# A change to a kernel

A Trainium2 kernel in Tile. Each change is traced through the code before it is run; then its result is given, and at the end why.

## The inputs

From the reference program:

~~~python
D_MODEL = 1024
BATCH = 1
SEQ = 256
DEPTH = 2
CHUNK = 64
Q_BLOCK = 128
N_MEM = 256
EPS = 1e-6
NEG_INF = -1e30
ROPE_THETA = 500000.0
RET_THETA = 10000.0
RET_HEADS = 4
RET_DK = 64
RET_DV = 128
MLA_HEADS = 8
MLA_Q_RANK = 256
MLA_KV_RANK = 128
MLA_NOPE = 64
MLA_ROPE = 32
MLA_DV = 64
DIFF_HEADS = 4
DIFF_HD = 64
DIFF_ROT = DIFF_HD // 4
N_BRANCH = 3
BRANCH_WIDTH = 512
CROSS_HEADS = 4
CROSS_HD = D_MODEL // CROSS_HEADS
D_FF = 2816
IN_SPLITS = (
    RET_HEADS * RET_DK,
    RET_HEADS * RET_DK,
    RET_HEADS * RET_DV,
    RET_HEADS * RET_DV,
    MLA_Q_RANK,
    MLA_KV_RANK + MLA_ROPE,
    2 * DIFF_HEADS * DIFF_HD,
    2 * DIFF_HEADS * DIFF_HD,
    2 * DIFF_HEADS * DIFF_HD,
    N_BRANCH * D_MODEL,
)
IN_WIDTH = sum(IN_SPLITS)
D_MIX = D_MODEL
SB_HEAD_DIM = 64
SB_HEADS = (D_MIX // 2) // SB_HEAD_DIM
SB_WIDTH = SB_HEADS * SB_HEAD_DIM
SB_BLOCK = 128
GLA_HEADS = 4
GLA_DV = (D_MIX // 2) // GLA_HEADS
GLA_DK = GLA_DV // 2
GLA_RANK = 16
N_GROUPS = 4
def setup_inputs(seed=0):
    out = dict(first_inputs(seed))
    for name, value in second_inputs(seed + 1).items():
        if name != "x":
            out[name + "_2"] = value
    return out
def setup_inputs(seed=0):
    import zlib
    import numpy as np
    out = dict(_drawn_inputs(seed))
    spreads = {}
    factors = {'mla_q_norm': 6.889,
     'mla_kv_norm': 3.339,
     'b_ada_2': 3.95,
     'norm_mix_2': 8.0,
     'norm_ffn_2': 8.0,
     'b_gk_2': 8.0,
     'q_gain_2': 8.0,
     'k_gain_2': 8.0,
     'gla_gain_2': 8.0,
     'b_router_grp_2': 8.0,
     'b_router_exp_2': 8.0}
    for name, (base, spread) in spreads.items():
        noise = np.random.default_rng([zlib.crc32(name.encode()), seed]).standard_normal(out[name].shape)
        drawn = base * np.exp(spread * noise) if base else spread * noise
        out[name] = __import__('jax').numpy.asarray(drawn.astype(out[name].dtype))
    for name, factor in factors.items():
        out[name] = (out[name] * factor).astype(out[name].dtype)
    return out
~~~

## The kernel

This version passes the check below. Parts that the changes do not touch are left out, as marked.

~~~python
import math
from collections import deque
from contextlib import ExitStack, nullcontext
import numpy as np
import concourse.bacc as bacc
import concourse.bass as bass
import concourse.tile as tile
from concourse import mybir
F32 = mybir.dt.float32
F32R = mybir.dt.float32r
BF16 = mybir.dt.bfloat16
I32 = mybir.dt.int32
# ... lines 13 to 27 left out
HALVES = tuple(d // 2 for d, _ in ROPE_SETS)
NROPE = sum(HALVES)
HALF = (slice(0, 512), slice(512, 1024))
CAP = 32
SPLITS = 8
RAWS = ["raw%d" % i for i in range(4)]
PAIRS = ["pair%d" % i for i in range(2)]
RAWS2, SPLITS2 = RAWS[:3], SPLITS - 2 * len(PAIRS)
EXTRA2 = RAWS[3:] + PAIRS
ADA_UP, ADA_K, ADA_DOWN = range(1, 9), (2, 3, 4, 5), (0, 4, 9, 13)
MIX2 = ("win2", "wlr", "w_out2")
ORDERED = {mybir.EngineType.PE, mybir.EngineType.Activation, mybir.EngineType.DVE, mybir.EngineType.Pool}
# ... lines 40 to 73 left out
    same = (i[:, None] // CHUNK) == (i[None, :] // CHUNK)
# ... lines 75 to 144 left out
class Stream:
    def __init__(self, kern, keys, limit=None):
        self.kern, self.keys = kern, list(keys)
        self.raws, self.ready = [], deque()
        self.free, self.tags = deque(RAWS), []
        self.slots, self.used, self.pair = deque(["hl"] * SPLITS2 + PAIRS), deque(), None
# ... lines 151 to 154 left out
    def load(self, limit=None):
        while len(self.raws) < len(self.keys) and len(self.raws) != limit:
            name, index, _ = self.keys[len(self.raws)]
# ... lines 158 to 163 left out
    def slot(self, i):
# ... lines 165 to 168 left out
        name, index, _ = self.keys[i]
        few = name in MIX2 and (name != "win2" or index[1] > 1)
        tag = next((t for t in self.slots if not few or t == "hl"), None)
        if tag is None:
            return None
        self.slots.remove(tag)
# ... lines 175 to 177 left out
        tile = self.kern.rawp.tile([128, 2048], F32R, tag=tag, name="pair")
# ... lines 179 to 181 left out
    def pump(self, n=SPLITS):
        while n and self.emitted < len(self.items):
            i, c0, w = self.items[self.emitted]
            if i >= len(self.raws):
                return
            place = self.slot(i)
            if place is None:
                return
            last = self.emitted + 1 == len(self.items) or self.items[self.emitted + 1][0] != i
            self.ready.append((i, self.kern.split(place, self.raws[i], c0, w, self.keys[i][2] and self.emitted % 2)))
            self.emitted += 1
            if last:
                self.taken(i)
            n -= 1
    def take(self, name, index):
        self.pump()
# ... lines 198 to 200 left out
    def release(self):
        tag = self.used.popleft()
        if tag:
            self.slots.append(tag)
    def raw(self, name, index):
# ... lines 206 to 210 left out
class Kernel:
# ... lines 212 to 215 left out
    def pool(self, name, bufs=1, **kw):
        return self.ctx.enter_context(self.tc.tile_pool(name=name, bufs=bufs, **kw))
# ... lines 218 to 223 left out
    def load(self, ap, tag, cut=False):
        raw = self.rawp.tile([128, 2048], F32, tag=tag, name="raw")
        if ap.shape[0] == 256:
            self.nc.sync.dma_start(raw.rearrange("p (b n) -> p b n", b=2), ap.rearrange("(b p) n -> p b n", b=2))
            return raw
        n = ap.shape[-1]
        for c in (slice(0, n // 2), slice(n // 2, n)) if cut else (slice(0, n),):
            self.nc.sync.dma_start(raw[:, c], ap[:, c])
        return raw
    def split(self, place, raw, c0, n, pool=False):
        nc = self.nc
        hi, lo = place[:, :n], place[:, 512:512 + n]
        nc.scalar.activation(hi, raw[:, c0:c0 + n], AF.Copy)
        eng = nc.gpsimd if pool else nc.vector
        eng.tensor_tensor(out=lo, in0=raw[:, c0:c0 + n], in1=hi.bitcast(F32), op=ALU.subtract)
        return hi, lo
    def hilo(self, hi, lo, src):
        self.nc.scalar.activation(hi, src, AF.Copy)
        self.nc.vector.tensor_sub(lo, src, hi.bitcast(F32))
    def mm3(self, out, x, w, start, stop):
        (xh, xl), (wh, wl) = x, w
        te = self.nc.tensor
        te.matmul(out, xh, wh, start=start, stop=False)
        te.matmul(out, xh, wl, start=False, stop=False)
        te.matmul(out, xl, wh, start=False, stop=stop)
# ... lines 249 to 266 left out
    def need(self, flag):
        for _ in range(1000):
# ... lines 269 to 274 left out
    def drain(self):
        for _ in range(1000):
# ... lines 277 to 282 left out
    def dense(self, keys, kt, n, lhs, outs, mid=None):
        total = len(keys) * kt
        for i, key in enumerate(keys):
            for s in range(kt):
                k = i * kt + s
                w = self.st.take(*key)
                for t in range(2):
                    self.mm3(outs[t][:, :n], lhs(k, t), w, k == 0, k == total - 1)
                self.st.release()
# ... lines 292 to 294 left out
    def staggered(self, keys, lhs):
        outs = self.mm("first")
        parts = []
        te = self.nc.tensor
        def run(t):
            for k0 in (0, 4):
                if t == 0:
                    parts.extend(self.st.take(*keys[k0 // 4]) for _ in range(4))
# ... lines 303 to 305 left out
                for k in range(k0, k0 + 4):
                    te.matmul(outs[t], lhs(k, t)[1], parts[k][0], start=False, stop=(k == 7))
                    if t == 1:
                        self.st.release()
                        self.st.pump(1)
        return outs, run
    def dense_out(self, keys, lhs, tail, closing=None, mid=(), ada=None):
        ys = [self.mm("y%d" % t) for t in range(2)]
# ... lines 314 to 316 left out
        for k, c in items[:head]:
            xs = [lhs(k, t) for t in range(2)]
            w = self.st.take(*keys[k // 2])
            for t in range(2):
                self.mm3(ys[t][c], xs[t], w, k == 0, k == total - 1)
            self.st.release()
# ... lines 323 to 325 left out
        xs = {(k, t): lhs(k, t) for k, _ in items[head:] for t in range(2)}
# ... lines 327 to 329 left out
        parts = [(k, c, self.st.take(*keys[k // 2])) for k, c in items[head:]]
        for c in range(2):
            for k, cc, w in parts:
                if cc == c:
                    self.mm3(ys[0][c], xs[k, 0], w, k == 0, k == total - 1)
        def rest(n, pump=0):
            for k, c, w in parts[:n]:
                self.mm3(ys[1][c], xs[k, 1], w, k == 0, k == total - 1)
                self.st.release()
            del parts[:n]
            self.st.pump(pump)
        return ys, rest
# ... lines 342 to 350 left out
        g = self.gainp.tile([128, 1024], F32, tag="gain", name="gain")
# ... lines 352 to 356 left out
    def to_fm_g(self, src, dst, nk):
        for k0 in range(0, nk, 4):
# ... lines 359 to 364 left out
            self.hilo(dst[0][:, k0:k0 + w, :], dst[1][:, k0:k0 + w, :], v)
            yield 0.5
    def to_fm(self, src, dst, nk):
        for _ in self.to_fm_g(src, dst, nk):
            pass
# ... lines 370 to 379 left out
    def A1(self, name):
        return self.A(name).rearrange("p a b -> p (a b)")
    def post_load(self, post):
        if post is None:
            return None
        if post[0] == "norm":
            return self.gain(post[1])
        return self.mod(*post[1:])
# ... lines 388 to 394 left out
    def add_post(self, y, t, post, g, u, junk):
        nc, x = self.nc, self.x[t]
        if post[0] == "gate":
            for i, c in enumerate(HALF):
                nc.vector.tensor_mul(u[:, c], y[i], g[:, c])
            yield
            for i, c in enumerate(HALF):
                nc.vector.tensor_add(x[:, c], x[:, c], u[:, c])
            yield
            return
        ms = self.small.tile([128, 2], F32, tag="ms", name="ms")
        rs = self.small.tile([128, 1], F32, tag="r", name="rs")
        f = 2.0 if post[2] else 1.0
        for i, c in enumerate(HALF):
            self.square_sum(ms[:, i:i + 1], y[i], D / f ** 2, junk[:, c])
            if i == 0:
                nc.vector.tensor_mul(u[:, c], y[i], g[:, c])
        self.rstd2(rs, ms, EPS * f ** 2)
        nc.vector.tensor_mul(u[:, HALF[1]], y[1], g[:, HALF[1]])
        yield
        for c in HALF:
            nc.vector.scalar_tensor_tensor(x[:, c], u[:, c], rs, x[:, c], op0=ALU.mult, op1=ALU.add)
        yield
    def pre_norm(self, x, g, sh, junk, h):
# ... lines 419 to 421 left out
        for i, c in enumerate(HALF):
# ... lines 423 to 426 left out
        if sh is not None:
            nc.vector.tensor_mul(h[:, HALF[1]], x[:, HALF[1]], g[:, HALF[1]])
        for c in HALF:
# ... lines 430 to 433 left out
    def boundary(self, ys, rest, post, gp, gn, first=None, filler=None):
        tiles = [(self.A1("u"), self.A1("h")) for t in range(2)]
        hT = self.new_h() if gn is not None else None
        posts = [self.add_post(ys[t], t, post, gp, *tiles[t]) if ys is not None else iter((0, 0)) for t in range(2)]
# ... lines 438 to 453 left out
        rest = rest or (lambda n, pump=0: None)
# ... lines 455 to 463 left out
        self.st.pump(2)
# ... lines 465 to 471 left out
    def finish(self, keys, lhs, post, pre, closing=None, mid=(), ada=None, tail=SPLITS, experts=False, **kw):
        gp = self.post_load(post)
# ... lines 474 to 476 left out
        ys, rest = self.dense_out(keys, lhs, tail, closing, mid, ada)
        if experts:
            return self.into_experts(ys, rest, gp, gn)
        return self.boundary(ys, rest, post, gp, gn, **kw)
    def setup(self):
        nc, a = self.nc, self.a
        self.queues, self.ready, self.clock, self.flags = (deque(), deque()), [0, 0], 0.0, set()
# ... lines 484 to 490 left out
        self.rawp = self.pool("raw")
# ... lines 492 to 496 left out
        for c in HALF:
# ... lines 498 to 502 left out
    def open_splits(self, keys, limit=None):
        self.hl_ctx = ExitStack()
        self.hlp = self.hl_ctx.enter_context(self.tc.tile_pool(name="hl", bufs=SPLITS - 2 * len(PAIRS), side="right"))
        if keys:
            self.st = Stream(self, keys, limit)
    def close_splits(self):
        self.hl_ctx.close()
    def setup_rope(self):
# ... lines 511 to 515 left out
        with self.tc.tile_pool(name="ropew", bufs=1) as wp:
            mrow = self.A1("mrow")[0:1, 0:256]
# ... lines 518 to 567 left out
    def ffn(self, l, which, hT, ps, pre, first):
# ... lines 569 to 571 left out
        with tc.tile_pool(name="ffn", bufs=1) as fp:
# ... lines 573 to 576 left out
            def act_T(j, act, ah, al):
# ... lines 578 to 582 left out
                self.hilo(ah, al, tp.rearrange("p (a b) -> p a b", a=2))
# ... lines 584 to 604 left out
    def rope(self, x, heads, si, rot, tmpp):
        nc = self.nc
        half = rot // 2
        o = sum(HALVES[:si])
        c = self.cos[:, :, o:o + half].unsqueeze(2).to_broadcast([128, 2, heads, half])
        s = self.sin[:, :, o:o + half].unsqueeze(2).to_broadcast([128, 2, heads, half])
        x1, x2 = x[:, :, :, 0:half], x[:, :, :, half:rot]
        t1, t2 = (tmpp.tile([128, 512], F32, tag="rt", name="rt")[:, :2 * heads * half].rearrange(
            "p (t h d) -> p t h d", t=2, h=heads) for _ in range(2))
# ... lines 614 to 637 left out
    def transposes(self, dst, blocks, rows=128):
        for _ in self.transposes_g(dst, blocks, rows):
            pass
# ... lines 641 to 645 left out
        te = self.nc.tensor
# ... lines 647 to 672 left out
        te = self.nc.tensor
# ... lines 674 to 697 left out
    def mix(self, l, hT, ps, pre):
# ... lines 699 to 704 left out
        with ExitStack() as es:
# ... lines 706 to 760 left out
            for half in range(2):
                ps = self.mm("mq%d" % half)
                for k in range(2):
                    w = self.st.take("wq_b", (l, 0))
                    for t in range(2):
                        self.mm3(ps[t][:, :384], lat(k, t), w, k == 0, k == 1)
                    self.st.release()
                dst = qtm[:, :, half * 4:(half + 1) * 4, :]
# ... lines 769 to 786 left out
            for half in range(2):
                pk = self.mm("mkv%d" % half)
                w = self.st.take("wkv_b", (l, 0))
                for t in range(2):
                    self.mm3(pk[t], lat(2, t), w, True, True)
                self.st.release()
                for t in range(2):
                    v = pk[t].rearrange("p (h d) -> p h d", h=4)
                    nc.scalar.activation(ktm[:, t, half * 4:half * 4 + 4, 0:64], v[:, :, 0:64], AF.Copy)
                    nc.vector.tensor_copy(
                        vm[:, t].rearrange("p (h d) -> p h d", h=8)[:, half * 4:half * 4 + 4, :], v[:, :, 64:128])
# ... lines 798 to 803 left out
            def latent_pairs():
                last = None
                for hp in range(5):
# ... lines 807 to 820 left out
                    if hp:
# ... lines 822 to 830 left out
                        self.hilo(mh[:, hp - 1, :], ml[:, hp - 1, :], o[:, :256])
# ... lines 832 to 933 left out
            for n, name in enumerate(("latent", "diff", "ret")):
                Gs = []
                for c in range(2):
                    ps = projection(6 + 2 * n + c, "gate")
# ... lines 938 to 974 left out
    def cross(self, l, fin, pre, first):
# ... lines 976 to 978 left out
        with ExitStack() as es:
# ... lines 980 to 985 left out
            def memory():
                for t in range(2):
                    m, mn = self.A1("m"), self.A1("mn")
# ... lines 989 to 1023 left out
            def heads(hs):
                last = None
                for h in list(hs) + [None]:
# ... lines 1027 to 1055 left out
                    if last is not None:
# ... lines 1057 to 1064 left out
                        for t in range(2):
                            self.hilo(ot[t][0][:, 2 * h0:2 * h0 + 2, :], ot[t][1][:, 2 * h0:2 * h0 + 2, :],
# ... lines 1067 to 1095 left out
    def ada_step(self, l, i, k, fp):
        nc = self.nc
        gain = {1: "n_mix2", 4: "n_ffn2"}.get(i)
# ... lines 1099 to 1120 left out
        def run(j):
            n, raw = self.st.raw(*self.ada_key(l, i, k)[:2])
            b, c = j // 2, HALF[j % 2]
            w, act = raw[:, b * 1024 + c.start:b * 1024 + c.stop], self.cact[:, 2 * k + b:2 * k + b + 1]
# ... lines 1125 to 1132 left out
            if j == 3:
                self.st.taken(n)
# ... lines 1135 to 1139 left out
    def setup_block2(self):
# ... lines 1141 to 1144 left out
        masks = self.A1("masks")[:, 0:384].rearrange("p (a b) -> p a b", a=3)
# ... lines 1146 to 1148 left out
        self.down = self.misc[:, 38:46]
# ... lines 1150 to 1175 left out
    def mix2(self, l, hT, ps, pre):
        nc, a, tc = self.nc, self.a, self.tc
        te, A, hfull = nc.tensor, self.A, self.hfull
# ... lines 1179 to 1185 left out
        self.rawc = self.moe_ctx.enter_context(tc.tile_pool(name="rawc", bufs=1))
        self.ahead = []
        def fetch(*places):
            for place in places:
                chunk = self.expert_load(l, len(self.ahead), place)()
                self.ahead.append((place, lambda chunk=chunk: chunk))
        fetch((self.rawc, "raw"), *[(self.rawp, tag) for tag in EXTRA2])
# ... lines 1193 to 1240 left out
        wlh, wll = self.st.take("wlr", (l,))
# ... lines 1242 to 1247 left out
        self.st.release()
# ... lines 1249 to 1291 left out
        def stick(pairs):
            ps = w = None
            for hp in list(pairs) + [None]:
                if w is not None:
# ... lines 1296 to 1302 left out
                    self.hilo(oh[:, last, :], ol[:, last, :], o[:, 0:256])
# ... lines 1304 to 1341 left out
        def linear():
# ... lines 1343 to 1357 left out
            S = self.A1("S")[:, 0:768].rearrange("p (a b c) -> p a b c", a=2, b=3)
# ... lines 1359 to 1436 left out
        def closing():
            es.close()
            self.rawa = self.moe_ctx.enter_context(tc.tile_pool(name="rawa", bufs=3))
        out = self.finish([("w_out2", (l, i)) for i in range(4)], lo, ("gate", l, 2), pre, closing=closing, experts=True,
# ... lines 1441 to 1443 left out
    def halves(self):
        return [self.A1("raw"), self.A1("raw")]
    def expert_load(self, l, i, pool):
        q, k = divmod(i, 12)
        ap = self.a["w_gu"][l, q, k] if k < 8 else self.a["w_dn"][l, q, k - 8]
        def run():
            if callable(pool):
                raws = pool()
                for j, raw in enumerate(raws):
                    self.nc.sync.dma_start(raw, ap[:, j * 1024:(j + 1) * 1024])
                return lambda e: raws[e // 2][:, e % 2 * 512:(e % 2 + 1) * 512]
            raw = pool[0].tile([128, 2048], F32, tag=pool[1], name="raw")
            self.nc.sync.dma_start(raw, ap)
            return lambda e: raw[:, e * 512:(e + 1) * 512]
        return run
    def spread(self, l, pre):
        ids = [(l, 5)] + ([] if pre is None else [(pre[1], pre[2] + 1), (pre[1], pre[2])])
        rows = self.A1("rows")
        for j, (m, i) in enumerate(ids):
            self.nc.sync.dma_start(rows[j:j + 1, :], self.mod_dram[m:m + 1, i * D:(i + 1) * D])
        self.vectors = []
        n = len(ids)
        for j in range(n):
            g = self.gainp.tile([128, 1024], F32, tag="gain", name="vector")
            for i, c in enumerate(HALF):
                ps = self.bank("vector")
                self.nc.tensor.matmul(ps, self.ident[0:n, j:j + 1].to_broadcast([n, 128]), rows[0:n, c], start=True, stop=True)
                self.copy(g[:, c], ps)
            self.vectors.append(g)
    def router_bias(self, i):
        nc, te, l = self.nc, self.nc.tensor, self.layer
        work = self.A1("rb")
        rows, sh, total = work[0:8, 0:128], work[:, 128:136], work[:, 136:172]
        terms = work[:, 172:460].rearrange("p (k e) -> p k e", k=8)
        nc.sync.dma_start(rows, self.mod_dram[l, i * D:(i + 1) * D].rearrange("(k p) -> k p", p=128))
        yield 8
        tp = self.tp("shT")
        te.transpose(tp[:, 0:8], rows, self.ident[0:8, 0:8])
        nc.vector.tensor_copy(sh, tp[:, 0:8])
        nc.gpsimd.tensor_tensor(out=terms, in0=self.wr.rearrange("p (k e) -> p k e", k=8),
                                in1=sh.unsqueeze(2).to_broadcast([128, 8, 36]), op=ALU.mult)
        yield 3
        nc.vector.reduce_sum(total, terms.rearrange("p k e -> p e k"), AX.X)
        yield 2
        tp = self.tp("rbias")
        te.matmul(tp[:, 0:36], self.ones, total, start=True, stop=True)
        self.rbias = self.small.tile([128, 36], F32, tag="rbias", name="rbias", bufs=1)
        nc.vector.tensor_add(self.rbias, tp[:, 0:36], self.br)
        yield 0
    def into_experts(self, ys, rest, gate, gn):
        nc, x = self.nc, self.x
        gain, sh = gn
        tiles = [(self.A1("u"), self.A1("h")) for t in range(2)]
        self.router = self.mm("router")
        ms = [self.small.tile([128, 2], F32, tag="ms", name="ms") for t in range(2)]
        self.rs = [self.small.tile([128, 1], F32, tag="rse%d" % t, name="rs", bufs=1) for t in range(2)]
        hT = [self.A("hT").rearrange("p a (k t) -> p (a k) t", k=4) for t in range(2)]
        def add(t):
            (u, h), pool = tiles[t], nc.gpsimd
            a, b = HALF
            for i in (0, 1):
                nc.vector.tensor_mul(u[:, HALF[i]], ys[t][i], gate[:, HALF[i]])
            later, now = (nc.vector, pool) if t == 0 else (pool, nc.vector)
            later.tensor_tensor(out=x[t][:, b], in0=x[t][:, b], in1=u[:, b], op=ALU.add)
            nc.vector.tensor_add(x[t][:, a], x[t][:, a], u[:, a])
            nc.vector.tensor_mul(h[:, a], x[t][:, a], gain[:, a])
            now.tensor_tensor(out=h[:, b], in0=x[t][:, b], in1=gain[:, b], op=ALU.mult)
            self.square_sum(ms[t][:, 0:1], x[t][:, a], D, u[:, a])
        def logits(t, i, scalar):
            tp = self.tp("hT")
            for j in range(4):
                k = 4 * i + j
                nc.tensor.transpose(tp[:, j * 128:(j + 1) * 128], tiles[t][1][:, k * 128:(k + 1) * 128], self.ident)
            v = tp.rearrange("p (a b) -> p a b", a=4)
            if scalar:
                nc.scalar.activation(hT[t][:, 4 * i:4 * i + 4, :], v, AF.Copy)
            else:
                nc.vector.tensor_copy(hT[t][:, 4 * i:4 * i + 4, :], v)
            yield
            for k in range(4 * i, 4 * i + 4):
                nc.tensor.matmul(self.router[t][:, 0:36], hT[t][:, k, :], self.wr[:, k * 36:(k + 1) * 36],
                                 start=(k == 0), stop=(k == 7))
            yield
        def scaled(t):
            u, h = tiles[t]
            for c in HALF:
                nc.scalar.activation(u[:, c], h[:, c], AF.Copy, scale=self.rs[t])
                nc.gpsimd.tensor_tensor(out=u[:, c], in0=u[:, c], in1=sh[:, c], op=ALU.add)
            return u
        L = self.small.tile([128, 2, 36], F32, tag="L", name="L", bufs=1)
        def scale_logits(t):
            nc.vector.scalar_tensor_tensor(L[:, t, :], self.router[t][:, 0:36], self.rs[t], self.rbias,
                                           op0=ALU.mult, op1=ALU.add)
        add(0)
        self.square_sum(ms[0][:, 1:2], x[0][:, HALF[1]], D, tiles[0][0][:, HALF[1]])
        rest(8)
        a, b = logits(0, 0, True), logits(0, 1, True)
        next(a), next(b), next(a), next(b)
        add(1)
        self.rstd2(self.rs[0], ms[0])
        a, b = logits(1, 0, True), logits(1, 1, False)
        next(a)
        self.square_sum(ms[1][:, 1:2], x[1][:, HALF[1]], D, tiles[1][0][:, HALF[1]])
        self.rstd2(self.rs[1], ms[1])
        next(b), next(a), next(b)
# ... lines 1549 to 1554 stand in the diff
        with self.moe_ctx as es:
# ... lines 1556 to 1562 stand in the diff
            m1, m2, e2, w1, comb = T1("m1"), T1("m2"), T1("e2"), T1("w1"), T1("comb", 32)
            with tc.manual_schedule(engines=ORDERED):
                gl = L[:, :, 0:4]
                el = L[:, :, 4:36].rearrange("p t (g e) -> p t g e", g=4)
                gmax, gfirst, goh = T1("gmax"), T1("gfirst"), T1("goh", 4)
                ve.reduce_max(gmax, gl, AX.X)
                ve.tensor_tensor(out=goh, in0=gl, in1=gmax.unsqueeze(2).to_broadcast([128, 2, 4]), op=ALU.is_ge)
                ve.tensor_sub(ge, gl, gmax.unsqueeze(2).to_broadcast([128, 2, 4]))
                nc.scalar.activation(ge, ge, AF.Exp)
                ve.tensor_mul(goh, goh, self.down[:, 0:4].unsqueeze(1).to_broadcast([128, 2, 4]))
                ve.reduce_max(gfirst, goh, AX.X)
                ve.tensor_tensor(out=goh, in0=goh, in1=gfirst.unsqueeze(2).to_broadcast([128, 2, 4]), op=ALU.is_equal)
                se, sl = T1("se", 4, 8), T1("sl", 8)
                ve.tensor_mul(se, el, goh.unsqueeze(3).to_broadcast([128, 2, 4, 8]))
                ve.reduce_sum(sl, se.rearrange("p t g e -> p t e g"), AX.X)
                work, cnt = r2.tile([128, 8, 128], F32, tag="xg", name="work", bufs=2), T1("cnt", 8)
                gt, ge2 = [work[:, i, :].rearrange("p (t a b) -> p t a b", t=2, a=8) for i in range(2)]
                va = sl.unsqueeze(2).to_broadcast([128, 2, 8, 8])
                vb = sl.unsqueeze(3).to_broadcast([128, 2, 8, 8])
                ve.tensor_tensor(out=ge2, in0=va, in1=vb, op=ALU.is_ge)
                ve.tensor_tensor(out=gt, in0=va, in1=vb, op=ALU.is_gt)
                ve.tensor_mul(ge2, ge2, self.misc[:, 46:110].rearrange("p (a b) -> p a b", a=8).unsqueeze(1)
                              .to_broadcast([128, 2, 8, 8]))
                ve.tensor_max(gt, gt, ge2)
                ve.reduce_sum(cnt, gt, AX.X)
                selb = sm.tile([128, 2, 32], BF16, name="selb")
                gb = goh.unsqueeze(3).to_broadcast([128, 2, 4, 8])
                for t in range(2):
                    ve.scalar_tensor_tensor(selb[:, t, :].rearrange("p (g e) -> p g e", g=4),
                                            cnt[:, t, :].unsqueeze(1).to_broadcast([128, 4, 8]), 1.5, gb[:, t],
                                            op0=ALU.is_lt, op1=ALU.mult)
                count = self.tp("rank")
                te.matmul(count[:, 0:32], self.beforeb, selb[:, 0, :], start=True, stop=True)
                te.matmul(count[:, 32:64], self.onesb, selb[:, 0, :], start=True, stop=False)
                te.matmul(count[:, 32:64], self.beforeb, selb[:, 1, :], start=False, stop=True)
                te.matmul(count[:, 64:96], self.onesb, selb[:, 0, :], start=True, stop=False)
                te.matmul(count[:, 64:96], self.onesb, selb[:, 1, :], start=False, stop=True)
                rank, cmax, cint = T1("rank", 32), sm.tile([128, 1], F32, name="cmax"), sm.tile([128, 1], I32, name="cint")
                ve.tensor_scalar(rank, selb, -4096.0, 4096.0, op0=ALU.mult, op1=ALU.add)
                ve.tensor_add(rank, rank, count[:, 0:64].rearrange("p (t e) -> p t e", t=2))
            def weights():
                ve.reduce_sum(gs, ge, AX.X)
                ve.reciprocal(gs, gs)
                ve.tensor_scalar(o1, cnt, 0.5, None, op0=ALU.is_lt)
                ve.scalar_tensor_tensor(o2, cnt, 1.5, o1, op0=ALU.is_lt, op1=ALU.subtract)
                ve.reduce_max(m1, sl, AX.X)
                ve.tensor_mul(v2, o2, sl)
                ve.reduce_sum(m2, v2, AX.X)
                ve.tensor_sub(e2, m2, m1)
                nc.scalar.activation(e2, e2, AF.Exp)
                ve.tensor_scalar_add(w1, e2, 1.0)
                ve.reciprocal(w1, w1)
                ve.tensor_mul(w1, w1, gs)
                ve.tensor_mul(e2, e2, w1)
                ve.tensor_mul(o1, o1, w1.unsqueeze(2).to_broadcast([128, 2, 8]))
                ve.tensor_mul(o2, o2, e2.unsqueeze(2).to_broadcast([128, 2, 8]))
                ve.tensor_add(o1, o1, o2)
                ve.tensor_mul(comb.rearrange("p t (g e) -> p t g e", g=4), gb, o1.unsqueeze(2).to_broadcast([128, 2, 4, 8]))
            gain = lambda: self.gainp.tile([128, 1024], F32, tag="gain", name="raw")
            vectors = [lambda: [gain(), gain()], lambda: [self.A1("raw"), gain()]]
            free = [(self.rawp, tag) for tag in RAWS2]
            ring = [(self.rawa, "raw")] * 3 + [(rawb, "raw")] * 3
            def one_round(ahead):
                order = [load for _, load in ahead]
                if ahead:
                    places = deque(free + ring + vectors)
# ... lines 1629 to 1635 stand in the diff
                    place = places.popleft()
                    if len(order) < 24 or place not in vectors:
                        order.append(self.expert_load(l, len(order), place))
                def expert():
                    return order.pop(0)()
                P = [self.A1("P%d" % t) for t in range(2)]
                def places(e0, n):
                    for t in range(2):
                        ve.tensor_tensor(out=P[t].rearrange("p (e c) -> p e c", c=CAP)[:, e0:e0 + n, :],
                                         in0=rank[:, t, e0:e0 + n].unsqueeze(2).to_broadcast([128, n, CAP]),
                                         in1=self.misc[:, 2:2 + CAP].unsqueeze(1).to_broadcast([128, n, CAP]),
                                         op=ALU.is_equal)
                def gather(q, cuts=((0, 4), (4, 8)), xg=None):
                    if xg is None:
                        xg = r2.tile([128, 8, 128], F32, tag="xg", name="xg", bufs=2)
                    for k0, k1 in cuts:
                        ps = self.bank("gather")
                        for k in range(k0, k1):
                            for t in range(2):
                                te.matmul(ps[:, (k - k0) * 128:(k - k0 + 1) * 128], hm[t][:, k * 128:(k + 1) * 128],
                                          P[t][:, q * 128:(q + 1) * 128], start=(t == 0), stop=(t == 1))
                        v = ps[:, 0:(k1 - k0) * 128].rearrange("p (b s) -> p b s", b=k1 - k0)
                        if k0 < 4:
                            nc.scalar.activation(xg[:, k0:k1, :], v, AF.Copy)
                        else:
                            ve.tensor_copy(xg[:, k0:k1, :], v)
                    return xg
                def gate_up(q, k):
                    w = expert()
                    for e in range(4):
                        te.matmul(gu[32 * e:32 * e + 32, :], xg[:, k, 32 * e:32 * e + 32], w(e),
                                  start=(k == 0), stop=(k == 7))
                ys = [self.mm("ymoe%d" % t) for t in range(2)]
                gu = self.tp("gu")
                with tc.manual_schedule(engines=ORDERED) if ahead else nullcontext():
                    places(0, 4)
                    xg = gather(0, {0: ((0, 1), (1, 2)), 1: ((2, 4),), 3: ((4, 8),)}[0])
                    for k in range(8):
                        if k and k in {0: ((0, 1), (1, 2)), 1: ((2, 4),), 3: ((4, 8),)}:
                            gather(0, {0: ((0, 1), (1, 2)), 1: ((2, 4),), 3: ((4, 8),)}[k], xg)
                        gate_up(0, k)
                        if k == 0:
                            for e0, n in ((4, 4), (8, 8), (16, 8), (24, 8)):
                                places(e0, n)
                            if ahead:
                                weights()
                                ve.reduce_max(cmax, count[:, 64:96], AX.X)
                                ve.tensor_copy(cint, cmax)
                        if k == 7:
                            comb_tp = self.tp("comb")
                            for i in range(8):
                                for t in range(2):
                                    te.matmul(comb_tp[:, i * 4:(i + 1) * 4], P[t][:, i * 128:(i + 1) * 128],
                                              comb[:, t, i * 4:(i + 1) * 4], start=(t == 0), stop=(t == 1))
                            cw, cs = r2.tile([128, 8, 4], F32, name="cw"), r2.tile([128, 8], F32, name="cs")
                            ve.tensor_mul(cw, comb_tp[:, 0:32].rearrange("p (q e) -> p q e", q=8),
                                          self.misc[:, 34:38].unsqueeze(1).to_broadcast([128, 8, 4]))
                            ve.reduce_sum(cs, cw, AX.X)
                for q in range(8):
                    if q:
                        gu = self.tp("gu")
                        for k in range(8):
                            gate_up(q, k)
                    if q == 4 and ahead:
                        self.spread(l, pre)
                    if q < 7:
                        xg = gather(q + 1)
                    sil = r2.tile([128, 256], F32, tag="sil", name="sil", bufs=1)
                    nc.scalar.activation(sil, gu[:, 0:256], AF.Silu)
                    ve.scalar_tensor_tensor(sil, sil, cs[:, q:q + 1], gu[:, 256:512], op0=ALU.mult, op1=ALU.mult)
                    tp = self.tp("actT")
                    for f in range(2):
                        te.transpose(tp[:, f * 128:(f + 1) * 128], sil[:, f * 128:(f + 1) * 128], self.ident)
                    for t in range(2):
                        te.transpose(tp[:, 256 + t * 128:256 + (t + 1) * 128],
                                     P[t][:, q * 128:(q + 1) * 128], self.ident)
                    aT = r2.tile([128, 2, 128], F32, tag="aT", name="aT", bufs=1)
                    PT = r2.tile([128, 2, 128], F32R, tag="PT", name="PT", bufs=1)
                    ve.tensor_copy(aT, tp[:, 0:256].rearrange("p (f s) -> p f s", f=2))
# ... lines 1715 to 1734 stand in the diff
                        nc.sync.dma_start(self.out[t * 128:(t + 1) * 128, c], self.x[t][:, c])
            one_round(self.ahead)
            if pre is None:
                store()
# ... lines 1739 to 1744 stand in the diff
                    ve.tensor_scalar_add(rank, rank, -float(CAP))
                    one_round([])
                if pre is None:
                    store()
        if pre is None:
            return None
        gn = self.vectors[1:]
        self.open_splits(None)
        with tc.manual_schedule(engines=ORDERED):
            self.st.load()
            return self.boundary(None, lambda n, pump=0: self.st.pump({1: 0, 2: 0, 4: 4}[n]), None, None, gn,
                                 first=[("win2", (1, 0)), ("win2", (1, 1))])
    def body(self):
        self.setup()
        a = self.a
        keys = []
        for l in range(DEPTH):
            keys += self.ffn_keys(l, "1") + self.mix_keys(l) + self.cross_keys(l) + self.ffn_keys(l, "2")
        gn = lambda n, l, i: ("norm", a[n][l, i])
        pair = lambda name, l: [(name, (l, 0)), (name, (l, 1))]
        with self.tc.manual_schedule(engines=ORDERED):
            with ExitStack() as self.ctx:
                gain = self.pre_load(gn("g_ffn1", 0, 0))
                self.open_splits(keys + self.mix2_keys(0), 2)
                self.nc.sync.dma_start(self.x[1], a["x"][128:256, :])
                self.ada_setup()
                self.st.load()
                self.cb = self.pool("const1")
                h, ps = self.boundary(None, lambda n, pump=0: self.st.pump({1: 0, 2: 0, 4: 2}[n]), None, None, gain,
                                      first=pair("w13_1", 0))
                self.nc.scalar.activation(self.cact, self.cact, AF.Silu)
                self.spawn(self.setup_rope(), 50)
                for l in range(DEPTH):
                    h, ps = self.ffn(l, "1", h, ps, gn("g_mix", l, 0), pair("win", l))
                    fin = self.mix(l, h, ps, gn("g_cross", l, 0))
                    h, ps = self.cross(l, fin, gn("g_ffn2", l, 0), pair("w13_2", l))
                    pre, first = (gn("g_ffn1", 1, 0), pair("w13_1", 1)) if l == 0 else (("mod", 0, 0), pair("win2", 0))
                    h, ps = self.ffn(l, "2", h, ps, pre, first)
        with ExitStack() as self.ctx:
            self.cb = self.pool("const2")
            for l in range(DEPTH):
                with self.tc.manual_schedule(engines=ORDERED):
                    if l == 0:
                        self.setup_block2()
                    hm, logits = self.mix2(l, h, ps, ("mod", l, 3))
                nxt = self.moe(l, hm, logits, ("mod", 1, 0) if l == 0 else None)
                if nxt is not None:
                    h, ps = nxt
    def run(self):
        with self.ctx0:
            self.body()
            if not self.stored:
                for t in range(2):
                    self.nc.sync.dma_start(self.out[t * 128:(t + 1) * 128, :], self.x[t])
def build(nc, arrays):
    aps = {n: nc.dram_tensor(n, v.shape, mybir.dt.from_np(v.dtype), kind="ExternalInput").ap() for n, v in arrays.items()}
    out = nc.dram_tensor("out", (T, D), F32, kind="ExternalOutput").ap()
    with tile.TileContext(nc) as tc:
        Kernel(nc, tc, aps, out).run()
def kernel(**inputs):
    from concourse.bass_utils import run_bass_kernel_spmd
    arrays = {n: np.ascontiguousarray(v) for n, v in lay_out(**{k: np.asarray(v) for k, v in inputs.items()}).items()}
    nc = bacc.Bacc("TRN2", target_bir_lowering=False, num_devices=1)
    build(nc, arrays)
    nc.finalize()
    res = run_bass_kernel_spmd(nc, [arrays], core_ids=[0])
    return np.asarray(res.results[0]["out"]).reshape(1, T, D)
~~~

## The check

Each version is built for the chip and then run in the instruction-level simulator with its race detector on. The run must end, and the outputs must be finite and agree with the reference within bounds. A version can fail by a data race, a semaphore race, a deadlock, NaN or inf, wrong values, a read of memory that it has not written, or a refusal by the build. The simulator fills memory that was never written with NaN and refuses most reads of bytes that still belong to an earlier tile. Tile gives a tile its slot at its first write; tiles of one tag take their slots in the order in which the code first writes them, while other ready work may be reordered; a deadlock over slots is found when the kernel is built.

## Change 1, to the kernel above

~~~diff
--- before.py
+++ after.py
@@ -1549,6 +1549,11 @@
         scale_logits(0)
         scale_logits(1)
         return [scaled(t) for t in range(2)], L
+    def gated_add(self, ys, half, us):
+        c = HALF[half]
+        for t in range(2):
+            self.nc.vector.tensor_mul(us[t][:, c], ys[t][half], self.vectors[0][:, c])
+            self.nc.vector.tensor_add(self.x[t][:, c], self.x[t][:, c], us[t][:, c])
     def moe(self, l, hm, L, pre):
         nc, a, tc = self.nc, self.a, self.tc
         te, ve = nc.tensor, nc.vector
@@ -1556,7 +1561,6 @@
             sm = es.enter_context(tc.tile_pool(name="moes", bufs=1, side="right"))
             r2 = es.enter_context(tc.tile_pool(name="round2", bufs=2, side="right"))
             rawb = es.enter_context(tc.tile_pool(name="rawb", bufs=3, side="right"))
-            post = ("gate", l, 5)
             def T1(name, *shape):
                 return sm.tile([128, 2] + list(shape), F32, name=name)
             ge, gs, o1, o2, v2 = T1("ge", 4), T1("gs"), T1("o1", 8), T1("o2", 8), T1("v2", 8)
@@ -1629,7 +1633,7 @@
                     again = [place for place, _ in ahead if place != (self.hp, "hh")]
                     again = deque(again + list(places))
                 else:
-                    places, again = deque(), deque([(self.rawc, "raw")] + [(self.rawp, t) for t in EXTRA2] + ring)
+                    places, again = deque(), deque([(self.rawc, "raw"), (self.rawp, RAWS[3])] + ring)
                 while len(order) < 96:
                     if not places:
                         places, again = again, deque(again)
@@ -1715,20 +1719,30 @@
                     nc.scalar.activation(PT, tp[:, 256:512].rearrange("p (f s) -> p f s", f=2), AF.Copy)
                     dn = self.mm("dn")
                     y = self.hp.tile([128, 2, 2, 512], F32R, tag="hh", name="y")
-                    for half in range(2):
-                        for f in range(2):
-                            w = expert()
-                            for e in range(4):
-                                te.matmul(dn[half][32 * e:32 * e + 32, :], aT[:, f, 32 * e:32 * e + 32], w(e),
-                                          start=(f == 0), stop=(f == 1))
-                        self.hilo(y[:, 0, half, :], y[:, 1, half, :], dn[half])
-                        for t in range(2):
-                            for i in range(2):
+                    def down(half, f):
+                        w = expert()
+                        for e in range(4):
+                            te.matmul(dn[half][32 * e:32 * e + 32, :], aT[:, f, 32 * e:32 * e + 32], w(e),
+                                      start=(f == 0), stop=(f == 1))
+                    def combine(half):
+                        for i in range(2):
+                            for t in range(2):
                                 te.matmul(ys[t][half], PT[:, t, :], y[:, i, half, :],
                                           start=(q == 0 and i == 0), stop=(q == 7 and i == 1))
-                for t in range(2):
-                    for _ in self.add_post(ys[t], t, post, self.vectors[0], self.A1("u"), None):
-                        pass
+                    down(0, 0)
+                    down(0, 1)
+                    self.hilo(y[:, 0, 0, :], y[:, 1, 0, :], dn[0])
+                    down(1, 0)
+                    combine(0)
+                    if q == 7:
+                        us = [self.A1("u") for t in range(2)]
+                        self.gated_add(ys, 0, us)
+                    down(1, 1)
+                    with tc.manual_schedule(engines=ORDERED) if q == 7 else nullcontext():
+                        self.hilo(y[:, 0, 1, :], y[:, 1, 1, :], dn[1])
+                        combine(1)
+                        if q == 7:
+                            self.gated_add(ys, 1, us)
             def store():
                 for c in HALF:
                     for t in range(2):
@@ -1739,6 +1753,8 @@
                 self.stored = True
             if pre is not None:
                 self.st = Stream(self, self.mix2_keys(1), 2)
+                self.st.slots.rotate(len(PAIRS))
+                self.st.pump(2 * len(PAIRS))
             n = nc.values_load(cint[0:1, 0:1], min_val=0, max_val=T)
             with tc.If(n > CAP):
                 with tc.For_i(0, T // CAP - 1, 1):
~~~

### Trace

1. The diff in order.
 - New `gated_add(ys, half, us)`: two DVE operations per row tile; reads PSUM `ys[t][half]` and `self.vectors[0]`; writes `us[t]` and `x[t]`.
 - `post` is removed.
 - The round-two ring loses `pair0` and `pair1`, keeping `rawc`, `raw3` and six `ring` places.
 - The down projection is split into `down` and `combine`. The combine loops swap to i outside, t inside. At q == 7 two "u" tiles are taken and each half is gated early, the second under `manual_schedule`.
 - After round one, `slots.rotate(2)` and `pump(4)` fill the pair tags before the `If`.

2. Down and combine, values. At q=0, `down(0,0)` pops chunk 8, `down(0,1)` 9, `down(1,0)` 10, `down(1,1)` 11. The old order was half 0 f 0, half 0 f 1, half 1 f 0, half 1 f 1, so each chunk keeps its meaning. The middle trip q=3 pops 44 to 47 and the last pops 92 to 95. `dn[half]` starts at f==0 and stops at f==1, per half.

3. Does the swapped combine order disturb `start`? For bank `ys[t][half]` the sequence over the run is q=0 i=0 (start), q=0 i=1, ..., q=7 i=1 (stop). Each (t, half) receives i=0 then i=1 whichever loop is outside. Each half is 512 fp32 columns, one 2 KiB bank. The Trainium skill's PSUM page says a start clears the written bits over the whole bank in the quadrants written; `ys[0]` and `ys[1]` are full banks apart, so neither clears the other. The same holds for `dn[0]` and `dn[1]`, so `down(1,0)` ahead of `combine(0)` does no harm. Closed.

4. Does `combine(0)` read `y` before it is written? `self.hilo(y[:, 0, 0, :], y[:, 1, 0, :], dn[0])` precedes it in code and writes exactly `y[:, i, 0, :]`. The half-1 hilo follows `down(1,1)` and precedes `combine(1)`. PT and aT are written earlier in the trip. Tile places the waits. Closed.

5. `gated_add(ys, 0, us)` at q=7 comes after `combine(0)`, whose last matmul has stop at i=1. It reads `ys[t][0]` on DVE while PE fills `dn[1]` and later `ys[t][1]`: other banks, so no bank collision. `tensor_mul` has one PSUM input, with the gate and output in SBUF; the add is all SBUF. Both are legal. `self.vectors[0]` is the (l, 5) row, written by `spread` at q == 4 when `ahead` is set. Round two reuses it, as the old `add_post` call did. The arithmetic is x + y*g per half, identical to the "gate" branch. No other printed line reads `post` inside `moe`.

6. "u" tiles. `hm` from `scaled` is also "u" storage and is read by `gather` in round two, so it stays live. Formerly the two u tiles were used one after the other; now both live from half 0 to half 1. Can a slot wait close a cycle? `us` ends after `gated_add(ys, 1, us)`, which needs chunk 95. If chunk 95 sat in storage shared with `us` it could wait on `us`. Round-two places are `rawc`, `raw3`, `rawa`, `rawb`: none is an activation tile. In round one the callable places taken from `ahead` may recur, and the size of A's pool and the full `ahead` list are left out. As a gauge, `into_experts` keeps u, h for both t plus hT live, at least five, besides work tiles. Round one's end has hm and us, four, besides any chunks in such tiles. The printed lines show no shortage; a residual risk remains.

7. `manual_schedule` at q=7 holds hilo on ACT and DVE, `combine(1)` on PE, then DVE. Code order follows data order: dn[1] complete, y, matmul, multiply, add. No instruction in it depends on a later one. Inside the `For_i` it is the same straight chain.

8. Stream pump. Slots begin as four "hl", pair0, pair1; `rotate(2)` gives pair0, pair1, hl x4. Keys (1,0) and (1,1) of win2 have index at most 1, so `few` is false and the first tag is taken. A pair tile is 2048 columns, two split places of 1024. Four pumped items are the four pieces of key (1,0), as `staggered` takes four per key. They fill both pairs and touch no "hl", whose pool is opened only later by `open_splits(None)`. `split` reads raw0, loaded by the constructor under limit 2. Its engines are ACT and DVE or Pool, all on SBUF.

9. Are the pair slots free? Round one's chunks in `pair0` and `pair1` are first written earlier in code and fully read by its matmuls. Round two formerly wrote those tags while no split lived there; the ring now omits them, so the splits survive the `If` untouched. Closed by `deque([(self.rawc, "raw"), (self.rawp, RAWS[3])] + ring)`.

10. The fourth item is the last of raw 0, so `self.taken(0)` runs before the `If`. If that loads further keys, does one land in raw3, which round two writes? A live stream tile there, read only after the loop, would deadlock. The bodies of `load` and `taken` are left out. Block two's design bears on it: `fetch` in `mix2` claims raw3 and both pairs at the start, while keys win2 index 2 and up remain to be streamed, and holds them until the experts. `RAWS2` sets raw0 to raw2 apart. Later keys must therefore avoid raw3 for that fetch to be placed. On that evidence further loads go to raw2 and raw0, which round two does not use. Not proven, but no printed line contradicts it.

11. After the `If`: `rest(4)` pumps four pieces of key (1,1) into the four "hl" slots; then `pump(2)` finds no slot and returns. `staggered` takes eight pieces before its first release; 4 + 4 equals eight. Releases return the pairs, then the hl slots. Keys past index 1 accept only "hl", which key (1,1)'s releases return, so the pairs are clear for the next `fetch`.

12. Round-two ring: eight places, 96 chunks cycling, each loaded lazily by `expert()` after the earlier tile of its slot is read. A shorter ring only reduces prefetch.

13. Weighing: no certain fault on any printed line. The riskiest new access is the early split into the pair tags held across the `If`, closed by the ring without the pairs. The unseen reload in `taken` and the second "u" slot leave some chance of a slot deadlock. The forecast is a pass.

Verdict before the run: it passes the check (chance of passing: 69 in 100).

### Result

The version passed the check. It also gave the right result on a Trainium2 chip.

## Why change 1 passed

A near version deadlocked:

~~~text
DeadlockException: Deadlock detected!
Tile raw_16441 (needed by I-16442, InstDMACopy from kernel.py::231) is waiting for a slot of tag 'raw1' of pool 'raw' (bufs=1); all of that tag's slots are held by raw_15336.
Tile raw_16532 (needed by I-16533, InstDMACopy from kernel.py::231) is waiting for a slot of tag 'raw2' of pool 'raw' (bufs=1); all of that tag's slots are held by raw_15348.
Tile raw_15424 (needed by I-15366, BassTileConditionalBlock from kernel.py::1759) is waiting for a slot of tag 'pair0' of pool 'raw' (bufs=1); all of that tag's slots are held by pair_15338.
[cut]
~~~

From that version to this one:

~~~diff
--- before.py
+++ after.py
@@ -1634,5 +1634,5 @@
                     again = deque(again + list(places))
                 else:
-                    places, again = deque(), deque([(self.rawc, "raw")] + [(self.rawp, t) for t in EXTRA2] + ring)
+                    places, again = deque(), deque([(self.rawc, "raw"), (self.rawp, RAWS[3])] + ring)
                 while len(order) < 96:
                     if not places:
~~~

The riskiest place is the early fill of the pair tags. After `one_round(self.ahead)` the new `self.st.pump(2 * len(PAIRS))` splits the first win2 key into `pair0` and `pair1`, helped by `self.st.slots.rotate(len(PAIRS))`. Those splits are read only by `staggered`, after the `tc.If(n > CAP)` block. Pool `raw` has one slot per tag, so nothing inside the block may ask for either tag.

The line that keeps this right is `deque([(self.rawc, "raw"), (self.rawp, RAWS[3])] + ring)`: round two loads its chunks into `rawc`, `raw3` and the ring only. Before the change, round two could use `EXTRA2`, which includes both pairs, because no split lived there then.

The near version kept `EXTRA2`. Its message names the pair directly: a `raw` tile needed by the `BassTileConditionalBlock` waits for `pair0`, held by `pair_15338`. The conditional block is scheduled as one unit, while the holder's readers stand behind it, so the slot cannot be freed first. The waits on `raw1` and `raw2` are likely later loads stuck behind the same stall. That each tag has one slot is in the message (`bufs=1`) and in `self.rawp = self.pool("raw")`; Tile frees a tile's slot only after all its accessors are done. The build of the near version ended there, so it gave no program.

The trace in hindsight. The forecast was right. Steps 8 and 9 decided it: four pumped items fill two pair tiles, and the shortened ring keeps round two off them. Step 6 (slots of "u") and step 10 (where `load` and `taken` put later keys) rested on left-out lines; the pass settles that neither deadlocks the build. Step 11's account of slots returning through `release` also leaned on the bodies of `slot` and `take`, which are partly left out, and is consistent with the pass. The chip run settles the values there too.

To carry over. When a change fills single-slot tags before a Tile conditional block and reads them after it, check that no tile first written inside the block uses those tags.
